# Two-part transformer forward pass with pooling, local attention, convolution and gated projections

A Trainium2 kernel in raw Bass, and a series of changes to it. Each change is traced through the code, then its result is given.

Sync loads weight panels into the two slots of `w_raw`, Pool splits each panel into `w_hi` and a remainder `w_lo`, and PE forms each panel's product from three matmuls per chunk and half into the PSUM tiles `ring`. ACT takes the activations, squares and roots, while DVE evacuates PSUM, normalises, takes the softmax maxima and adds the residuals. The first part is a hardware loop over `DEPTH` layers with pooling, rotary attention in three groups, a squared-ReLU feed-forward in four blocks and a gate. The second part is unrolled: a gated convolution of 31 taps, tiled attention through a softplus, two layer normalisations and the output projection. Semaphores with absolute counts, derived from panel, source and unit numbers, order all engines and also the instructions within one engine.

## The kernel

This version passes the check below. Parts that the changes do not touch are left out, as marked.

~~~python
import math
import numpy as np
import concourse.bass as bass
from concourse import mybir
F32 = mybir.dt.float32
F32R = mybir.dt.float32r
I32 = mybir.dt.int32
ALU = mybir.AluOpType
ACT = mybir.ActivationFunctionType
P = 128
KC = 8
S = 1024
HALF = 512
ROUND = 12582912.0
TWO_PI = 2.0 * math.pi
PI_A = 6.28125
PI_B = float(np.float32(np.round((TWO_PI - PI_A) * 2 ** 20) / 2 ** 20))
PI_C = float(np.float32(TWO_PI - PI_A - PI_B))
BIG = 1.0e30
W_IN, W_OUT, FFN, GATE = 0, 20, 28, 92
PANELS = 108
BLOCKS = 4
HN1, CAT, HN2, HID, PLE, HN3 = 0, 8, 16, 24, 56, 58
SOURCES = 66
COMBINE = 14
ROTARY_STEPS, FFN_STEPS = 24, 8
STEPS = ROTARY_STEPS + BLOCKS * FFN_STEPS
TABLE_SIN, TABLE_COS = 8, 10
UNITS = 32
GROUPS = 3
GLU, QKV, Z_ATT, G_ATT, Z_CONV, G_CONV, W_OUT2, PANELS2 = 0, 8, 20, 24, 40, 44, 60, 68
XN, ATT, CONV, MERGED = 0, 8, 12, 16
TAPS = 31
# ... lines 34 to 41 left out
SMALL = 11
CAP = 40.0
TILES = [(hd, half, kb, max(0, kb * P - half * HALF)) for hd in range(8) for half in range(2)
         for kb in range(4 * half + 3, -1, -1)]
DIAGONAL = [kb // 4 == half for _, half, kb, _ in TILES]
FIRST = [kb == 4 * half + 3 for _, half, kb, _ in TILES]
LAST = [kb == 0 for _, _, kb, _ in TILES]
GROUP = [2 * hd + half for hd, half, _, _ in TILES]
class Tally:
    def __init__(self, sem):
        self.sem, self.base, self.n = sem, 0, 0
    def at(self, base):
        self.base, self.n = base, 0
    def signal(self, ins):
        ins.then_inc(self.sem, 1)
        self.n += 1
    def wait(self, eng, back=0):
        eng.wait_ge(self.sem, self.base + self.n - back)
def in_pattern(x, g):
    if g == 1:
        return x.rearrange("p (n i r) -> p r n i", n=2, i=128, r=4)
    if g == 2:
        return x.rearrange("p (i r) -> p r i", i=64, r=16)
    return x
def like_pattern(x, g):
    if g == 1:
        return x.rearrange("p (r n i) -> p r n i", r=4, n=2, i=128)
    if g == 2:
        return x.rearrange("p (r i) -> p r i", r=16, i=64)
    return x
def has_prev(g, j):
    return (g == 0 and j > 0) or (g == 1 and j % 2 == 1)
def two_blocks(nc, x, p, positions, norm1, w_in, pool_w, pool_scale, w_out, norm2, w_up, w_down,
# ... lines 75 to 77 left out
    DEPTH = norm1.shape[0]
    N1, S1 = DEPTH * PANELS, DEPTH * SOURCES
    L1 = DEPTH * 3
    D = x.shape[2]
    SCALE = 64 ** -0.5
    ALPHA = 2 ** 0.25
    cursor = [-(-nc.sbuf_base // 64) * 64]
    def place(name, shape, dt=F32, at=None):
        size = 4 * int(np.prod(shape[1:]))
        offset = cursor[0] if at is None else at
        if at is None:
            cursor[0] += -(-size // 32) * 32
        return nc.alloc_sbuf_tensor_at(name, shape, dt, offset=offset)
    TILE = 4 * S
# ... lines 92 to 167 left out
    ring = [nc.alloc_psum_tensor(f"ring{i}", [P, S], F32) for i in range(2)]
    aux = [nc.alloc_psum_tensor(f"aux{i}", [P, S], F32) for i in range(2)]
# ... lines 170 to 195 left out
    table_step = sem("table_step")
    dve_step = sem("dve_step")
    summed = sem("summed")
    rstd_ready = sem("rstd_ready")
    rotated = sem("rotated")
    source_ready = sem("source_ready")
    masked = sem("masked")
    max_ready = sem("max_ready")
    probs_taken = sem("probs_taken")
    dve_weighed = sem("dve_weighed")
    mix_done = sem("mix_done")
    combined = sem("combined")
    gated = sem("gated")
# ... lines 209 to 214 left out
    attn_taken = sem("attn_taken")
    rows_taken = sem("rows_taken")
    shares_exped = sem("shares_exped")
    sigmoided = sem("sigmoided")
    normed = sem("normed")
    glued = sem("glued")
    convolved = sem("convolved")
    v2_taken = sem("v2_taken")
    v2_turned = sem("v2_turned")
    z_scored = sem("z_scored")
    z_summed = sem("z_summed")
    z_attended = sem("z_attended")
    z_capped = sem("z_capped")
# ... lines 228 to 237 left out
    ln_step = sem("ln_step")
    ln_squared = sem("ln_squared")
    ln_silued = sem("ln_silued")
    ln_summed = sem("ln_summed")
    ln_root = sem("ln_root")
    merging = sem("merging")
    y_turned = sem("y_turned")
    y_taken = sem("y_taken")
    N = dict(panels=PANELS, sources=SOURCES, norms=3, squares=24)
    w_in_d = w_in.rearrange("l (k p) f -> l p k f", p=P)
    w_out_d = w_out.rearrange("l (k p) f -> l p k f", p=P)
    w_up_d = w_up.rearrange("l (k p) f -> l p k f", p=P)
    w_down_d = w_down.rearrange("l (b k p) f -> l b p k f", p=P, k=KC)
    w_gate_d = w_gate.rearrange("l (k p) f -> l p k f", p=P)
    w_ple_d = w_ple.rearrange("l (k p) f -> l p k f", p=P)
    p_d = p.rearrange("l o (t q) c -> l (o q) t c", q=P)
    x_d = x.rearrange("o (t q) d -> (o q) t d", q=P)
    pool_w_d = pool_w.rearrange("l (c e) i o -> l c e i o", e=2)
    def settled(eng):
        eng.wait_ge(consts_made, 2)
    from contextlib import ExitStack
    ctx = ExitStack()
    ctx.enter_context(nc.allow_non_contiguous_dma(reason="gains go to one feature per partition"))
    block = ctx.enter_context(nc.Block())
    @block.sync
    def _(sp):
# ... lines 264 to 276 left out
        assert len(small_loads) == SMALL
        def panel(n, slot, src, kc=KC):
            sp.wait_ge(w_ready, n)
            sp.dma_start(w_raw[:, slot, 0:kc], src).then_inc(raw_loaded[slot], 16)
        with sp.Fori(0, DEPTH) as l:
            N0 = l * PANELS
# ... lines 283 to 285 left out
            sp.dma_start(pool_gain[:], pool_scale[l].rearrange("(k q) -> q k", q=P)).then_inc(gains_loaded, 16)
            sp.wait_ge(consts_made, 1)
            for c in range(2):
                for e in range(2):
# ... lines 290 to 305 left out
        for dst, src in small_loads:
            sp.dma_start(dst, src).then_inc(small_loaded, 16)
        w_in2_d = w_in_2[0].rearrange("(k q) f -> q k f", q=P)
        w_ap_d = w_att_proj_2[0].rearrange("(k q) f -> q k f", q=P)
        w_cp_d = w_conv_proj_2[0].rearrange("(k q) f -> q k f", q=P)
        w_out2_d = w_out_2[0].rearrange("(k q) f -> q k f", q=P)
        def panel2(m, src, f, kc=KC):
            panel(N1 + m - 1, m % 2, src[:, :, f * P:(f + 1) * P], kc)
        for f in range(4):
# ... lines 315 to 332 left out
            sp.wait_ge(y_taken, f + 1)
            sp.dma_start(out_d[:, :, f * P:f * P + P], y_out[:, :, f * P:f * P + P]).then_inc(out_stored, 16)
        sp.wait_ge(out_stored, 16 * KC)
    @block.gpsimd
    def _(pool):
        made = Tally(mix_step)
        def step(ins, alone=False):
            made.signal(ins)
            made.wait(pool)
            if alone:
                settled(pool)
        g = nc.gpsimd
        step(g.memset(pool_bd[:], 0.0))
        step(g.memset(small[:, 3:4], 1e-5))
        g.memset(small[:, 0:1], 1e-6).then_inc(consts_made, 1)
        step(g.memset(ident[:], 0.0))
        step(g.affine_select(out=ident[:], in_=ident[:], compare_op=ALU.not_equal, fill=1.0, base=0, pattern=[[-1, P]], channel_multiplier=1))
# ... lines 350 to 365 left out
        for c in range(2):
            for e in range(2):
                w = (2, 4, 8, 16)[2 * c + e]
                step(g.memset(small[64 * e:64 * e + 64, 1 + c:2 + c], 1.0 / w))
                for t in range(16):
                    ins = g.memset(first16[64 * e:64 * e + 64, c, t:t + 1], 1.0 / min(t + 1, w))
                step(ins)
        g.memset(neg_max[:], 0.0).then_inc(consts_made, 1)
        before = made.n
        def split(n, used, nth, slot, kc=KC):
            pool.wait_ge(raw_loaded[slot], nth)
            pool.wait_ge(panel_done, used)
            settled(pool)
            g.tensor_scalar(w_hi[:, slot, 0:kc], w_raw[:, slot, 0:kc], 1.0, None, ALU.mult).then_inc(w_hi_ready, 1)
            pool.wait_ge(w_hi_ready, n + 1)
            g.tensor_tensor(w_lo[:, slot, 0:kc], w_raw[:, slot, 0:kc], w_hi[:, slot, 0:kc].bitcast(F32), ALU.subtract).then_inc(w_ready, 1)
        MIX = 19
        with pool.Fori(0, DEPTH) as l:
            N0, R0 = l * PANELS, l * (PANELS * 8)
            def layer_split(f, b=0, kc=KC):
                split(N0 + b * 16 + f, N0 + b * 16 + max(f - 1, 0), R0 + b * 128 + 16 * (f // 2 + 1), f % 2, kc)
            for f in range(10):
                layer_split(f)
            made.at(before + l * MIX)
            pool.wait_ge(slot_free, N0 + 2)
            pool.wait_ge(v_turned, l * 6 + 2)
            settled(pool)
            def window(dst, src, w, part=slice(0, P)):
                step(g.tensor_copy(dst[part, 0:w], src[part, 0:w]), True)
                step(g.tensor_tensor(dst[part, w:S], src[part, w:S], src[part, 0:S - w], ALU.add), True)
            a, bb = mix[:, 0], mix[:, 1]
            top, low = slice(64, P), slice(0, 64)
            for c in range(2):
                window(a, pool_u[:, c], 1)
                if c == 1:
                    window(bb, a, 2)
                    window(a, bb, 4)
                window(bb, a, 2 if c == 0 else 8, top)
                step(g.tensor_copy(bb[low, :], a[low, :]), True)
                step(g.tensor_scalar(a[:, 16:S], bb[:, 16:S], small[:, 1 + c:2 + c], None, ALU.mult), True)
                step(g.tensor_tensor(a[:, 0:16], bb[:, 0:16], first16[:, c], ALU.mult), True)
                last = g.tensor_tensor(pool_u[:, c], a, pool_u[:, c], ALU.subtract)
                if c == 0:
                    step(last, True)
            last.then_inc(mix_done, 1)
            assert made.n == MIX
            for f in range(10, FFN):
                layer_split(f)
            with pool.Fori(0, BLOCKS) as b:
                for f in range(16):
                    layer_split(FFN + f, b)
            for f in range(8):
                layer_split(GATE + 2 * f)
                layer_split(GATE + 2 * f + 1, kc=2)
        def split2(m, kc=KC):
            split(N1 + m, N1 + m - 1, N1 * 8 + 16 * (m // 2 + 1), m % 2, kc)
        pool.wait_ge(attn_taken, DEPTH * GROUPS * UNITS // 2)
        g.memset(neg_tri[:], -1.0).then_inc(tri_made, 1)
        g.memset(neg_ones[:], -1.0).then_inc(tri_made, 1)
        pool.wait_ge(tri_made, 2)
        g.affine_select(out=neg_tri[:], in_=neg_tri[:], compare_op=ALU.is_ge, fill=0.0, base=0, pattern=[[-1, P]], channel_multiplier=1)\
            .then_inc(tri_made, 1)
        for m in range(Z_ATT):
            split2(m)
        d = 0
        for s in range(len(TILES) + 3):
            for i, buf, slots, cut in ((s - 1, soft, 4, z_soft_cut), (s - 2, stick, 2, z_weight_cut)):
                if 0 <= i < len(TILES) and DIAGONAL[i]:
                    pool.wait_ge(z_soft if buf is soft else z_weighed, i + 1)
                    o = buf[:, i % slots, TILES[i][3]:TILES[i][3] + P]
                    g.affine_select(out=o, in_=o, compare_op=ALU.is_ge, fill=0.0, base=-1, pattern=[[1, P]], channel_multiplier=-1)\
                        .then_inc(cut, 1)
        for m in range(Z_ATT, PANELS2):
            split2(m, 4 if (G_ATT <= m < Z_CONV or G_CONV <= m < W_OUT2) and m % 2 else KC)
    @block.tensor
    def _(pe):
        t = nc.tensor
        pe.wait_ge(consts_made, 2)
        def product(slot, src_hi, src_lo, kc, ready):
            for k in range(kc):
                pe.wait_ge(source_ready, ready + k + 1)
                for half in range(2):
                    cols = slice(half * HALF, half * HALF + HALF)
                    o = ring[slot][:, cols]
                    t.matmul(o, w_hi[:, slot, k], src_hi[:, k, cols], start=(k == 0), stop=False)
                    t.matmul(o, w_hi[:, slot, k], src_lo[:, k, cols], start=False, stop=False)
                    mm = t.matmul(o, w_lo[:, slot, k], src_hi[:, k, cols], start=False, stop=(k == kc - 1))
            return mm
        def panel(n, used, slot, src_hi, src_lo, ready, kc=KC):
            pe.wait_ge(w_ready, n + 1)
            pe.wait_ge(slot_free, used)
            product(slot, src_hi, src_lo, kc, ready).then_inc(panel_done, 1)
        def sum_squares(sumsq, n_summed, root):
            pe.wait_ge(summed, n_summed)
            pe.wait_ge(root_done, root)
            for half in range(2):
                mm = t.matmul(aux[0][:, half * HALF:half * HALF + HALF], ones[:], sumsq[:, half * HALF:half * HALF + HALF], start=True, stop=True)
            mm.then_inc(stat_done, 1)
# ... lines 464 to 471 left out
        with pe.Fori(0, DEPTH) as l:
            N0, S0 = l * PANELS, l * SOURCES
            A0 = l * (GROUPS * UNITS)
            def layer_panel(f, src_hi, src_lo, source, b=0, kc=KC):
                panel(N0 + b * 16 + f, N0 + b * 16 + max(f - 1, 0), f % 2, src_hi, src_lo, S0 + (b * 8 if source == HID else 0) + source, kc)
            def exchange(g, i):
                pe.wait_ge(slot_free, N0 + 2 + 6 * g + i + 1)
                pe.wait_ge(rotated, l * 12 + 4 * g + i)
                for half in range(2):
                    cols = slice(half * HALF, half * HALF + HALF)
                    mm = t.matmul(aux[1][:, cols], swap[:], qk[:, i, cols], start=True, stop=True)
                mm.then_inc(swapped, 1)
            def turn_v(g, i):
                pe.wait_ge(slot_free, N0 + 2 + 6 * g + 4 + i + 1)
                pe.wait_ge(v_taken, l * 6 + 2 * g + i)
                pe.wait_ge(attn_taken, l * (GROUPS * UNITS // 2) + g * UNITS // 2)
                for j in range(8):
                    mm = t.transpose(aux[0][:, j * P:j * P + P], v_feat[:, i, j * P:j * P + P], ident[:])
                mm.then_inc(v_turned, 1)
            def attention(g):
                A = A0 + g * UNITS
# ... lines 493 to 592 left out
        def panel2(m, src_hi, src_lo, source, kc=KC):
            panel(N1 + m, N1 + m - 1, m % 2, src_hi, src_lo, S1 + source, kc)
# ... lines 595 to 597 left out
        def turn_v2(i):
            pe.wait_ge(slot_free, N1 + QKV + 8 + i + 1)
            pe.wait_ge(v2_taken, i)
            for j in range(8):
                mm = t.transpose(aux[0][:, j * P:j * P + P], v2_feat[:, j * P:j * P + P], ident[:])
            mm.then_inc(v2_turned, 1)
# ... lines 604 to 610 left out
        def z_bank(i, col):
            return ring[i % 4 // 2][:, HALF * (i % 2) + col:HALF * (i % 2) + HALF]
# ... lines 613 to 646 left out
        def ln_sum(src, n):
            pe.wait_ge(ln_step, n)
            for half in range(2):
                mm = t.matmul(aux[1][:, half * HALF:half * HALF + HALF], ones[:], src[:, half * HALF:half * HALF + HALF], start=True, stop=True)
            mm.then_inc(ln_summed, 1)
# ... lines 652 to 676 left out
    def _(act):
# ... lines 678 to 682 left out
        def square(k, read, n_summed):
            act.wait_ge(*read)
            act.wait_ge(summed, n_summed)
            a.activation(aux[1][:], h[:, k], ACT.Square).then_inc(squared, 1)
        def root(n_stat, n_rstd):
            act.wait_ge(stat_done, n_stat)
            a.activation(rstd[:], aux[0][:], ACT.Sqrt, scale=1.0 / D, bias=small[:, 0:1]).then_inc(root_done, 1)
        for k in range(KC):
            square(k, (x_taken, k + 1), k)
        with act.Fori(0, DEPTH) as l:
            N0, S0 = l * PANELS, l * SOURCES
            A0 = l * (GROUPS * UNITS)
            def scaled(dst, gain):
                for k in range(KC):
                    a.activation(dst[:, k], h[:, k], ACT.Copy, scale=gain[:, k:k + 1]).then_inc(hi_ready, 1)
# ... lines 698 to 702 left out
            for g in range(GROUPS):
# ... lines 704 to 708 left out
                A = A0 + g * UNITS
                def take_outputs(pair):
# ... lines 711 to 720 left out
                    if g == 2:
                        src = src.rearrange("p (r i) -> p r i", r=2)
                    a.activation(dst, src, ACT.Copy).then_inc(attn_taken, 1)
                for u in range(UNITS):
                    c, j, e = u // 16, u // 2 % 8, u % 2
# ... lines 726 to 738 left out
            for i, where in enumerate((aux[0], aux[1], ring[0], ring[1], aux[0], aux[1])):
# ... lines 740 to 742 left out
                src = like_pattern(src, g)
                a.activation(in_pattern(dst, g), src, ACT.Copy).then_inc(rows_taken, 1)
            for g in range(GROUPS):
                act.wait_ge(combined, l * COMBINE + 2 + g + 1)
# ... lines 747 to 750 left out
            for f in range(8):
                square(f, (slot_free, N0 + W_OUT + f + 1), l * 24 + 8 + f)
            act.wait_ge(rstd_ready, l * 3 + 1)
            act.wait_ge(weights_spread, (l + 1) * 6)
            root(l * 3 + 2, l * 3 + 1)
            scaled(Q_hi, gains[:, 1])
            def hidden(b, f):
                act.wait_ge(dve_step, l * STEPS + ROTARY_STEPS + b * FFN_STEPS + f + 1)
                act.wait_ge(panel_done, N0 + b * 16 + (FFN + f + 1))
                a.activation(P_hi[:, f], tmp[:], ACT.Copy).then_inc(hi_ready, 1)
            with act.Fori(0, BLOCKS) as b:
                for f in range(8):
# ... lines 763 to 770 left out
            for f in range(8):
                act.wait_ge(slot_free, N0 + GATE + 2 * f + 1)
                a.activation(tmp[:], tmp[:], ACT.Sigmoid).then_inc(sigmoided, 1)
                square(f, (gated, l * 8 + f + 1), l * 24 + 24 + f)
        act.wait_ge(gated, 8 * DEPTH)
        act.wait_ge(panel_done, N1)
        root(L1 + 1, L1)
        for k in range(KC):
            act.wait_ge(normed, k + 1)
            a.activation(P_hi[:, k], h[:, k], ACT.Copy).then_inc(hi_ready, 1)
        def gate(m, col, func):
            act.wait_ge(slot_free, N1 + m)
            act.wait_ge(panel_done, N1 + m + 1)
            a.activation(tmp[:], ring[m % 2][:], func, bias=bias2[:, col:col + 1]).then_inc(slot_free, 1)
        act.wait_ge(small_loaded, 16 * SMALL)
        for f in range(4):
            m = GLU + 2 * f + 1
            act.wait_ge(panel_done, N1 + m + 1)
            act.wait_ge(slot_free, N1 + m - 1)
            a.activation(tmp[:], ring[1][:], ACT.Sigmoid, bias=bias2[:, 20 + f:21 + f]).then_inc(glued, 1)
        for i in range(4):
            act.wait_ge(v2_turned, i + 1)
            a.activation(v2[:, i].rearrange("p j c -> p (j c)"), aux[0][:], ACT.Copy).then_inc(v2_taken, 1)
        def z_cols(i):
            return slice(HALF * (i % 2) + TILES[i][3], HALF * (i % 2) + HALF)
        for s in range(len(TILES) + 4):
            i = s
            if i < len(TILES):
                x_ = soft[:, i % 4, TILES[i][3]:]
                act.wait_ge(z_capped, i + 1)
                a.activation(x_, x_, ACT.Exp).then_inc(z_exped, 1)
                act.wait_ge(z_exped, i + 1)
                a.activation(x_, x_, ACT.Ln, bias=1.0).then_inc(z_logged, 1)
            i = s - 2
            if 0 <= i < len(TILES):
# ... lines 806 to 816 left out
        def branch_high(f, source):
            act.wait_ge(branched, (f + 1) if source == ATT else 4 + f + 1)
            a.activation(branch_hi[:, f], (att2 if source == ATT else conv_out)[:, f], ACT.Copy).then_inc(hi_ready, 1)
        for f in range(4):
            gate(Z_ATT + f, 12 + f, ACT.Silu)
            branch_high(f, ATT)
        def ln_square(k, src, n):
            act.wait_ge(ln_step, n)
            a.activation(aux[1][:], src, ACT.Square).then_inc(ln_squared, 1)
        def ln_deviation(n, width):
            act.wait_ge(ln_summed, n)
            a.activation(rstd[:], aux[1][:], ACT.Sqrt, scale=1.0 / width, bias=small[:, 3:4]).then_inc(ln_root, 1)
        for f in range(8):
            gate(G_ATT + 2 * f, 28 + f, ACT.Sigmoid)
            if f == 7:
                for k in range(4):
                    ln_square(k, conv_out[:, k], LN_CENTRED1 + (3 + k if k else 0))
        ln_deviation(2, 512)
        for k in range(4):
            act.wait_ge(ln_step, LN_SCALED1 + k)
            a.activation(conv_out[:, k], conv_out[:, k], ACT.Silu, scale=conv_par[:, 1, k:k + 1], bias=conv_par[:, 2, k:k + 1]).then_inc(ln_silued, 1)
        for f in range(4):
            gate(Z_CONV + f, 24 + f, ACT.Silu)
            branch_high(f, CONV)
        for f in range(8):
            act.wait_ge(merging, f)
            gate(G_CONV + 2 * f, 36 + f, ACT.Sigmoid)
        for k in range(KC):
            act.wait_ge(merging, k + 1)
            a.activation(merged_hi[:, k], merged[:, k], ACT.Copy).then_inc(hi_ready, 1)
        for k in range(KC):
            ln_square(k, resid[:, k], LN_CENTRED2 + (7 + k if k else 0))
        ln_deviation(4, D)
        for k in range(KC):
            act.wait_ge(ln_step, LN_SCALED2 + k)
            a.activation(resid[:, k], resid[:, k], ACT.Identity, scale=out_par[:, 1, k:k + 1], bias=out_par[:, 2, k:k + 1]).then_inc(ln_silued, 1)
    @block.vector
    def _(dve):
        v = nc.vector
        t_step, d_step = Tally(table_step), Tally(dve_step)
        def step(tally, ins):
            tally.signal(ins)
            tally.wait(dve)
# ... lines 860 to 871 left out
        def take_y(k):
            dve.wait_ge(y_turned, k + 1)
            v.tensor_copy(y_out[:, :, k * P:k * P + P], ring[k % 2][:].rearrange("p (b c) -> p b c", b=8)).then_inc(y_taken, 1)
        def add_squares(sumsq, f, n_squared, n_summed):
            dve.wait_ge(squared, n_squared)
            if f == 0:
                v.tensor_copy(sumsq[:], aux[1][:]).then_inc(summed, 1)
            else:
                dve.wait_ge(summed, n_summed)
                v.tensor_tensor(sumsq[:], aux[1][:], sumsq[:], ALU.add).then_inc(summed, 1)
        for k in range(KC):
            dve.wait_ge(x_turned, k + 1)
# ... lines 884 to 889 left out
        with dve.Fori(0, DEPTH) as l:
# ... lines 891 to 893 left out
            def low_parts(hi, lo, gain, source, stat):
                for k in range(KC):
                    dve.wait_ge(hi_ready, S0 + source + k + 1)
                    if k == KC - 1:
                        dve.wait_ge(stat_done, stat)
                    v.scalar_tensor_tensor(lo[:, k], h[:, k], gain[:, k:k + 1], hi[:, k].bitcast(F32), ALU.mult, ALU.subtract)\
                        .then_inc(source_ready, 1)
            def invert_rms(n):
                dve.wait_ge(root_done, n)
                v.reciprocal(rstd[:], rstd[:]).then_inc(rstd_ready, 1)
                dve.wait_ge(rstd_ready, n)
                settled(dve)
            def low_part(lo, hi, src, source):
                dve.wait_ge(hi_ready, S0 + source + 1)
                v.tensor_tensor(lo, src, hi.bitcast(F32), ALU.subtract).then_inc(source_ready, 1)
            dve.wait_ge(gains_loaded, (l + 1) * (16 * 8))
            dve.wait_ge(panel_done, N0)
            dve.wait_ge(gated, l * 8)
            dve.wait_ge(summed, l * 24 + 8)
            low_parts(P_hi, P_lo, gains[:, 0], HN1, l * 3 + 1)
            invert_rms(l * 3 + 1)
            for f in range(2):
                dve.wait_ge(panel_done, N0 + f + 1)
                v.tensor_tensor(pool_u[:, f], ring[f][:], rstd[:], ALU.mult).then_inc(slot_free, 1)
            for g in range(GROUPS):
                if g == 1:
                    dve.wait_ge(mix_done, l + 1)
                for i in range(6):
                    n = 2 + 6 * g + i
# ... lines 923 to 926 left out
                    if 1 <= i <= 4:
# ... lines 928 to 934 left out
                        d_step.wait(dve)
                        v.tensor_tensor(qk[:, c], qk[:, c], tmp[:], ALU.add).then_inc(rotated, 1)
                A = A0 + g * UNITS
                dve.wait_ge(rotated, l * 12 + 4 * g + 4)
                def take_probs(u):
                    n = 2 * P if has_prev(g, u // 2 % 8) else P
                    dve.wait_ge(probs_turned, A + u + 1)
                    if u >= 2:
                        dve.wait_ge(attended, A + u - 1)
                    v.tensor_copy(tmp[:, HALF + 256 * (u % 2):HALF + 256 * (u % 2) + n], ring[1][:, HALF * (u % 2):HALF * (u % 2) + n])\
                        .then_inc(probs_taken, 1)
                for u in range(UNITS):
                    c, j, e = u // 16, u // 2 % 8, u % 2
                    col = row_max[:, g, j, 2 * c + e:2 * c + e + 1]
                    n = 2 * P if has_prev(g, j) else P
                    m = mask[:].rearrange("p b k -> p (b k)")[:, 2 * P - n:2 * P] if g < 2 else mask_pair[:]
                    dve.wait_ge(scored, A + u + 1)
                    if u >= 2:
                        dve.wait_ge(probs_turned, A + u - 1)
                    settled(dve)
                    v.tensor_tensor_reduce(out=tmp[:, 256 * (u % 2):256 * (u % 2) + n], in0=ring[0][:, HALF * (u % 2):HALF * (u % 2) + n],
                                           in1=m, scale=1.0, scalar=-3.0e38, op0=ALU.add, op1=ALU.max, accum_out=col).then_inc(masked, 1)
                    dve.wait_ge(masked, A + u + 1)
                    v.tensor_scalar(neg_max[:, u % 2:u % 2 + 1], col, -SCALE, None, ALU.mult).then_inc(max_ready, 1)
                    if u >= 2:
                        take_probs(u - 2)
                take_probs(UNITS - 2)
                take_probs(UNITS - 1)
            dve.wait_ge(panel_done, N0 + 20)
            for c in range(2):
                dve.wait_ge(hi_ready, S0 + CAT + c + 1)
                v.scalar_tensor_tensor(P_lo[:, c], ring[c][:], pool_gain[:, c:c + 1], P_hi[:, c].bitcast(F32), ALU.mult, ALU.subtract)\
                    .then_inc(source_ready, 1)
            C = Tally(combined)
            C.at(l * COMBINE)
            def comb(ins, last=True):
                C.signal(ins)
                if last:
                    C.wait(dve)
# ... lines 974 to 996 left out
            def residual(n, f):
                dve.wait_ge(panel_done, n + 1)
                v.tensor_tensor(h[:, f], ring[f % 2][:], h[:, f], ALU.add).then_inc(slot_free, 1)
            for f in range(8):
                residual(N0 + W_OUT + f, f)
                if f >= 1:
                    add_squares(sumsq_Q, f - 1, l * 24 + 8 + f, l * 24 + 8 + f - 1)
            add_squares(sumsq_Q, 7, l * 24 + 16, l * 24 + 15)
            dve.wait_ge(slot_free, N0 + FFN)
            low_parts(Q_hi, Q_lo, gains[:, 1], HN2, l * 3 + 2)
            invert_rms(l * 3 + 2)
            assert d_step.n == ROTARY_STEPS
            def up(b, f):
                dve.wait_ge(panel_done, N0 + b * 16 + (FFN + f + 1))
                v.scalar_tensor_tensor(tmp[:], ring[f % 2][:], 0.0, rstd[:], ALU.max, ALU.mult).then_inc(slot_free, 1)
                dve.wait_ge(slot_free, N0 + b * 16 + (FFN + f + 1))
                at = l * STEPS + ROTARY_STEPS + b * FFN_STEPS
                v.tensor_tensor(tmp[:], tmp[:], tmp[:], ALU.mult).then_inc(dve_step, 1)
                dve.wait_ge(dve_step, at + f + 1)
                dve.wait_ge(hi_ready, S0 + b * 8 + (HID + f + 1))
                v.tensor_tensor(P_lo[:, f], tmp[:], P_hi[:, f].bitcast(F32), ALU.subtract).then_inc(source_ready, 1)
                dve.wait_ge(source_ready, S0 + b * 8 + (HID + f + 1))
            with dve.Fori(0, BLOCKS - 1) as b:
# ... lines 1020 to 1032 left out
            for c in range(2):
                low_part(P_lo[:, c], P_hi[:, c], ring[c][:], PLE + c)
            dve.wait_ge(p_turned, (l + 1) * 2)
            low_parts(Q_hi, Q_lo, gains[:, 2], HN3, l * 3 + 3)
            invert_rms(l * 3 + 3)
            for f in range(8):
                dve.wait_ge(panel_done, N0 + GATE + 2 * f + 1)
                if f >= 1:
                    dve.wait_ge(gated, l * 8 + f)
                v.tensor_tensor(tmp[:], ring[0][:], rstd[:], ALU.mult).then_inc(slot_free, 1)
                dve.wait_ge(sigmoided, l * 8 + f + 1)
                dve.wait_ge(panel_done, N0 + GATE + 2 * f + 2)
                v.tensor_tensor(tmp[:], ring[1][:], tmp[:], ALU.mult).then_inc(slot_free, 1)
                dve.wait_ge(slot_free, N0 + GATE + 2 * f + 2)
                v.tensor_tensor(h[:, f], h[:, f], tmp[:], ALU.add).then_inc(gated, 1)
                if f >= 1:
                    add_squares(sumsq_P, f - 1, l * 24 + 24 + f, l * 24 + 24 + f - 1)
            add_squares(sumsq_P, 7, l * 24 + 32, l * 24 + 31)
        dve.wait_ge(const_loaded, 16 * 3)
        dve.wait_ge(gated, 8 * DEPTH)
        invert_rms(L1 + 1)
        def low_part2(lo, hi, src, source):
            dve.wait_ge(hi_ready, S1 + source + 1)
            v.tensor_tensor(lo, src, hi.bitcast(F32), ALU.subtract).then_inc(source_ready, 1)
        for k in range(KC):
            v.scalar_tensor_tensor(h[:, k], h[:, k], final_gain[:, k:k + 1], rstd[:], ALU.mult, ALU.mult).then_inc(normed, 1)
            if k >= 1:
                dve.wait_ge(normed, k)
                low_part2(P_lo[:, k - 1], P_hi[:, k - 1], h[:, k - 1], XN + k - 1)
        dve.wait_ge(normed, KC)
        dve.wait_ge(stat_done, L1 + 1)
        low_part2(P_lo[:, 7], P_hi[:, 7], h[:, 7], XN + 7)
        dve.wait_ge(small_loaded, 16 * SMALL)
        dve.wait_ge(source_ready, S1 + 8)
        for f in range(4):
            dve.wait_ge(panel_done, N1 + GLU + 2 * f + 1)
            v.tensor_scalar(conv_in[:, f], ring[0][:], bias2[:, 16 + f:17 + f], None, ALU.add).then_inc(slot_free, 1)
            dve.wait_ge(slot_free, N1 + GLU + 2 * f + 1)
            dve.wait_ge(glued, f + 1)
            v.tensor_tensor(conv_in[:, f], conv_in[:, f], tmp[:], ALU.mult).then_inc(slot_free, 1)
        dve.wait_ge(slot_free, N1 + QKV)
        conv = Tally(convolved)
        todo = [(w, c) for w in range(TAPS - 1, -1, -1) for c in range(4)]
        def convolve(n):
            for w, c in todo[:n]:
                tap, shift = taps[:, c, w:w + 1], TAPS - 1 - w
                if shift == 0:
                    ins = v.tensor_scalar(conv_out[:, c], conv_in[:, c], tap, conv_par[:, 0, c:c + 1], ALU.mult, ALU.add)
                else:
                    conv.wait(dve, 3)
                    ins = v.scalar_tensor_tensor(conv_out[:, c, shift:], conv_in[:, c, 0:S - shift], tap, conv_out[:, c, shift:], ALU.mult, ALU.add)
                conv.signal(ins)
            del todo[:n]
        for i in range(12):
            dve.wait_ge(panel_done, N1 + QKV + i + 1)
            if i < 8:
                dst = (q2 if i < 4 else k2)[:, i % 4]
                v.tensor_scalar(dst, ring[i % 2][:], bias2[:, i:i + 1], SCALE if i < 4 else 1.0, ALU.add, ALU.mult).then_inc(slot_free, 1)
            else:
                dve.wait_ge(v2_turned, i - 8)
                v.tensor_scalar(v2_feat[:], ring[i % 2][:], bias2[:, i:i + 1], None, ALU.add).then_inc(slot_free, 1)
            convolve(7)
        dve.wait_ge(slot_free, N1 + Z_ATT)
        later_sums = Tally(z_later)
        for s in range(len(TILES) + 2):
            i = s
            if i < len(TILES):
# ... lines 1100 to 1103 left out
                col = TILES[i][3]
                v.tensor_scalar(soft[:, i % 4, col:], ring[i % 4 // 2][:, HALF * (i % 2) + col:HALF * (i % 2) + HALF], CAP, None, ALU.min).then_inc(z_capped, 1)
            i = s - 1
            if 0 <= i < len(TILES):
                dve.wait_ge(z_logged, i + 1)
                col = TILES[i][3]
                v.tensor_tensor(soft[:, i % 4, col:], ring[i % 4 // 2][:, HALF * (i % 2) + col:HALF * (i % 2) + HALF], soft[:, i % 4, col:], ALU.max).then_inc(z_soft, 1)
            i = s - 2
            if 0 <= i < len(TILES) and not LAST[i]:
# ... lines 1113 to 1119 left out
                later_sums.wait(dve)
                if FIRST[i]:
                    later_sums.signal(v.tensor_copy(new[:, col:], x_[:, col:]))
                else:
                    before = TILES[i - 1][3]
                    if before > col:
                        v.tensor_copy(new[:, col:before], x_[:, col:before])
                    later_sums.signal(v.tensor_tensor(new[:, before:], old[:, before:], x_[:, before:], ALU.add))
        def branch(m, f, src, source):
            dve.wait_ge(slot_free, N1 + m + 1)
            v.tensor_tensor(src[:, f], src[:, f], tmp[:], ALU.mult).then_inc(branched, 1)
            dve.wait_ge(branched, (f + 1) if source == ATT else 4 + f + 1)
            low_part2(branch_lo[:, f], branch_hi[:, f], src[:, f], source + f)
# ... lines 1133 to 1136 left out
        ln = Tally(ln_step)
        def ln_do(ins, wait=True):
            ln.signal(ins)
            if wait:
                ln.wait(dve)
        def centre(src, chunks, width, n):
            dve.wait_ge(ln_summed, n)
            ln_do(v.tensor_scalar(spare[:], aux[1][:], 1.0 / width, None, ALU.mult))
            for k in range(chunks):
                ln_do(v.tensor_tensor(src[:, k], src[:, k], spare[:], ALU.subtract), k == chunks - 1)
        def add_ln_squares(chunks, first, squares):
            for k in range(chunks):
                dve.wait_ge(ln_squared, squares + k + 1)
                if k == 0:
                    ln_do(v.tensor_copy(stat_sum[:], aux[1][:]))
                else:
                    ln_do(v.tensor_tensor(stat_sum[:], aux[1][:], stat_sum[:], ALU.add))
        for f in range(8):
            m = G_ATT + 2 * f
            dve.wait_ge(slot_free, N1 + m + 1)
            dve.wait_ge(panel_done, N1 + m + 2)
            v.tensor_tensor(merged[:, f], ring[1][:], tmp[:], ALU.mult).then_inc(slot_free, 1)
            if f < 4:
                convolve(4)
            if f == 4:
                assert not todo
                conv.wait(dve)
                ln_do(v.tensor_tensor(stat_sum[:], conv_out[:, 0], conv_out[:, 1], ALU.add))
# ... lines 1165 to 1172 left out
        def invert_deviation(n):
            dve.wait_ge(ln_root, n)
            ln_do(v.reciprocal(rstd[:], rstd[:]))
        invert_deviation(1)
        for k in range(4):
            ln_do(v.tensor_tensor(conv_out[:, k], conv_out[:, k], rstd[:], ALU.mult), False)
        assert ln.n == LN_SCALED1 + 3
        for f in range(4):
            dve.wait_ge(ln_silued, f + 1)
            branch(Z_CONV + f, f, conv_out, CONV)
        for f in range(8):
            m = G_CONV + 2 * f
            dve.wait_ge(slot_free, N1 + m + 1)
            dve.wait_ge(panel_done, N1 + m + 2)
            v.scalar_tensor_tensor(tmp[:], ring[1][:], out_par[:, 0, f:f + 1], tmp[:], ALU.add, ALU.mult).then_inc(slot_free, 1)
            dve.wait_ge(slot_free, N1 + m + 2)
            v.tensor_tensor(merged[:, f], merged[:, f], tmp[:], ALU.add).then_inc(merging, 1)
        for k in range(KC):
            low_part2(merged_lo[:, k], merged_hi[:, k], merged[:, k], MERGED + k)
        dve.wait_ge(source_ready, S1 + MERGED + 8)
        for f in range(8):
            dve.wait_ge(panel_done, N1 + W_OUT2 + f + 1)
            v.scalar_tensor_tensor(resid[:, f], P_hi[:, f].bitcast(F32), ALPHA, ring[f % 2][:], ALU.mult, ALU.add).then_inc(slot_free, 1)
            dve.wait_ge(slot_free, N1 + W_OUT2 + f + 1)
            ln_do(v.scalar_tensor_tensor(resid[:, f], P_lo[:, f].bitcast(F32), ALPHA, resid[:, f], ALU.mult, ALU.add))
            if f == 0:
# ... lines 1199 to 1213 left out
_INS = ["x", "p", "positions", "norm1", "w_in", "pool_w", "pool_scale", "w_out", "norm2", "w_up", "w_down", "norm3",
        "w_gate", "w_ple", "final_norm", "w_in_2", "b_in_2", "conv_w_2", "conv_b_2", "conv_ln_g_2", "conv_ln_b_2",
        "w_att_proj_2", "w_conv_proj_2", "b_conv_proj_2", "w_out_2", "ln_g_2", "ln_b_2"]
def rotary_rates():
    rot, half = 16, 8
    inv = np.float32(500000.0) ** (-np.arange(0, rot, 2, dtype=np.float32) / np.float32(rot))
    r = np.zeros((2, 64), np.float32)
    r[:, 0:half], r[:, half:rot] = -inv, inv
    return r.reshape(P, 1)
def kernel(**inputs):
# ... lines 1224 to 1227 left out
    for name in _INS:
        a = np.ascontiguousarray(inputs[name])
        arrays[f"in_{name}"] = a
        args.append(nc.dram_tensor(f"in_{name}", a.shape, mybir.dt.from_np(a.dtype), kind="ExternalInput").ap())
    arrays["rates"] = rotary_rates()
    args.append(nc.dram_tensor("rates", (P, 1), F32, kind="ExternalInput").ap())
    out = nc.dram_tensor("out", (1, S, P * KC), F32, kind="ExternalOutput").ap()
# ... lines 1235 to 1238 left out
~~~

## The check

Each version is built for the chip and then run in the instruction-level simulator with its race detector on. The run must end, and the outputs must be finite and agree with the reference within bounds. A version can fail by a data race (a PSUM bank conflict among them), a semaphore race, a deadlock, NaN or inf, wrong values, a read of memory that it has not written, or a refusal by the build. The simulator fills memory that was never written with NaN and refuses most reads of bytes that still belong to an earlier tile.

## Change 1, to the kernel above

~~~diff
--- before.py
+++ after.py
@@ -218,6 +218,7 @@
     sigmoided = sem("sigmoided")
     normed = sem("normed")
     glued = sem("glued")
+    conv_ready = sem("conv_ready")
     convolved = sem("convolved")
     v2_taken = sem("v2_taken")
     v2_turned = sem("v2_turned")
@@ -253,8 +254,6 @@
     p_d = p.rearrange("l o (t q) c -> l (o q) t c", q=P)
     x_d = x.rearrange("o (t q) d -> (o q) t d", q=P)
     pool_w_d = pool_w.rearrange("l (c e) i o -> l c e i o", e=2)
-    def settled(eng):
-        eng.wait_ge(consts_made, 2)
     from contextlib import ExitStack
     ctx = ExitStack()
     ctx.enter_context(nc.allow_non_contiguous_dma(reason="gains go to one feature per partition"))
@@ -336,11 +335,9 @@
     @block.gpsimd
     def _(pool):
         made = Tally(mix_step)
-        def step(ins, alone=False):
+        def step(ins):
             made.signal(ins)
             made.wait(pool)
-            if alone:
-                settled(pool)
         g = nc.gpsimd
         step(g.memset(pool_bd[:], 0.0))
         step(g.memset(small[:, 3:4], 1e-5))
@@ -375,7 +372,6 @@
         def split(n, used, nth, slot, kc=KC):
             pool.wait_ge(raw_loaded[slot], nth)
             pool.wait_ge(panel_done, used)
-            settled(pool)
             g.tensor_scalar(w_hi[:, slot, 0:kc], w_raw[:, slot, 0:kc], 1.0, None, ALU.mult).then_inc(w_hi_ready, 1)
             pool.wait_ge(w_hi_ready, n + 1)
             g.tensor_tensor(w_lo[:, slot, 0:kc], w_raw[:, slot, 0:kc], w_hi[:, slot, 0:kc].bitcast(F32), ALU.subtract).then_inc(w_ready, 1)
@@ -389,10 +385,9 @@
             made.at(before + l * MIX)
             pool.wait_ge(slot_free, N0 + 2)
             pool.wait_ge(v_turned, l * 6 + 2)
-            settled(pool)
             def window(dst, src, w, part=slice(0, P)):
-                step(g.tensor_copy(dst[part, 0:w], src[part, 0:w]), True)
-                step(g.tensor_tensor(dst[part, w:S], src[part, w:S], src[part, 0:S - w], ALU.add), True)
+                step(g.tensor_copy(dst[part, 0:w], src[part, 0:w]))
+                step(g.tensor_tensor(dst[part, w:S], src[part, w:S], src[part, 0:S - w], ALU.add))
             a, bb = mix[:, 0], mix[:, 1]
             top, low = slice(64, P), slice(0, 64)
             for c in range(2):
@@ -401,12 +396,12 @@
                     window(bb, a, 2)
                     window(a, bb, 4)
                 window(bb, a, 2 if c == 0 else 8, top)
-                step(g.tensor_copy(bb[low, :], a[low, :]), True)
-                step(g.tensor_scalar(a[:, 16:S], bb[:, 16:S], small[:, 1 + c:2 + c], None, ALU.mult), True)
-                step(g.tensor_tensor(a[:, 0:16], bb[:, 0:16], first16[:, c], ALU.mult), True)
+                step(g.tensor_copy(bb[low, :], a[low, :]))
+                step(g.tensor_scalar(a[:, 16:S], bb[:, 16:S], small[:, 1 + c:2 + c], None, ALU.mult))
+                step(g.tensor_tensor(a[:, 0:16], bb[:, 0:16], first16[:, c], ALU.mult))
                 last = g.tensor_tensor(pool_u[:, c], a, pool_u[:, c], ALU.subtract)
                 if c == 0:
-                    step(last, True)
+                    step(last)
             last.then_inc(mix_done, 1)
             assert made.n == MIX
             for f in range(10, FFN):
@@ -902,7 +897,6 @@
                 dve.wait_ge(root_done, n)
                 v.reciprocal(rstd[:], rstd[:]).then_inc(rstd_ready, 1)
                 dve.wait_ge(rstd_ready, n)
-                settled(dve)
             def low_part(lo, hi, src, source):
                 dve.wait_ge(hi_ready, S0 + source + 1)
                 v.tensor_tensor(lo, src, hi.bitcast(F32), ALU.subtract).then_inc(source_ready, 1)
@@ -951,7 +945,6 @@
                     dve.wait_ge(scored, A + u + 1)
                     if u >= 2:
                         dve.wait_ge(probs_turned, A + u - 1)
-                    settled(dve)
                     v.tensor_tensor_reduce(out=tmp[:, 256 * (u % 2):256 * (u % 2) + n], in0=ring[0][:, HALF * (u % 2):HALF * (u % 2) + n],
                                            in1=m, scale=1.0, scalar=-3.0e38, op0=ALU.add, op1=ALU.max, accum_out=col).then_inc(masked, 1)
                     dve.wait_ge(masked, A + u + 1)
~~~

The change removes the helper `settled` and every wait on `consts_made` made through it on Pool and DVE, and adds an unused semaphore `conv_ready`. Two things are to be checked: whether Pool's memset of `neg_max` is still ordered before DVE's first write of it through other semaphores, and whether each Pool instruction in `split` and `window` is ordered after the writes it depends on by its remaining waits.

Pool's `g.memset(neg_max[:], 0.0).then_inc(consts_made, 1)` makes the second increment of `consts_made`, and PE's stream opens with `pe.wait_ge(consts_made, 2)`. Each panel's last matmul raises `panel_done`. In layer 0 DVE waits for `panel_done` at 1 and 2 before the two `pool_u` products, and its first `v.tensor_scalar(neg_max[:, u % 2:u % 2 + 1], ...)` stands after them. The chain from Pool through PE to DVE orders both writes, and with them every constant that Pool wrote ahead of that memset.

In `split`, `raw_loaded[slot]` covers the load. `panel_done` at `used`, at least n - 1, covers panel n - 2, the slot's last user. The subtraction waits for `w_hi_ready` at `n + 1`.

In the pooling loop `slot_free` at `N0 + 2` covers `pool_u`, and `step` still waits on `mix_step` after each of 8 + 11 = 19 signalled instructions, the value of `MIX`. The `small` memsets read there were stepped earlier, and so was the last of each sixteen `first16` memsets, which Pool's cores finish after the fifteen ahead of it in their queue. Only the memset of `neg_max` came after them, and Pool never reads `neg_max`, so the removed waits ordered nothing that Pool needs.

Verdict: it passes the check.

Result: the version passed the check.

## Change 2, on top of change 1

~~~diff
--- before.py
+++ after.py
@@ -242,6 +242,7 @@
     ln_summed = sem("ln_summed")
     ln_root = sem("ln_root")
     merging = sem("merging")
+    ln_pad = sem("ln_pad")
     y_turned = sem("y_turned")
     y_taken = sem("y_taken")
     N = dict(panels=PANELS, sources=SOURCES, norms=3, squares=24)
@@ -427,7 +428,7 @@
             for i, buf, slots, cut in ((s - 1, soft, 4, z_soft_cut), (s - 2, stick, 2, z_weight_cut)):
                 if 0 <= i < len(TILES) and DIAGONAL[i]:
                     pool.wait_ge(z_soft if buf is soft else z_weighed, i + 1)
-                    o = buf[:, i % slots, TILES[i][3]:TILES[i][3] + P]
+                    o = buf[:, i % slots, 0:P]
                     g.affine_select(out=o, in_=o, compare_op=ALU.is_ge, fill=0.0, base=-1, pattern=[[1, P]], channel_multiplier=-1)\
                         .then_inc(cut, 1)
         for m in range(Z_ATT, PANELS2):
@@ -781,7 +782,7 @@
         for f in range(4):
             m = GLU + 2 * f + 1
             act.wait_ge(panel_done, N1 + m + 1)
-            act.wait_ge(slot_free, N1 + m - 1)
+            act.wait_ge(conv_ready, f)
             a.activation(tmp[:], ring[1][:], ACT.Sigmoid, bias=bias2[:, 20 + f:21 + f]).then_inc(glued, 1)
         for i in range(4):
             act.wait_ge(v2_turned, i + 1)
@@ -825,7 +826,7 @@
             gate(G_ATT + 2 * f, 28 + f, ACT.Sigmoid)
             if f == 7:
                 for k in range(4):
-                    ln_square(k, conv_out[:, k], LN_CENTRED1 + (3 + k if k else 0))
+                    ln_square(k, conv_out[:, k], LN_CENTRED1 + 1 * k)
         ln_deviation(2, 512)
         for k in range(4):
             act.wait_ge(ln_step, LN_SCALED1 + k)
@@ -834,13 +835,12 @@
             gate(Z_CONV + f, 24 + f, ACT.Silu)
             branch_high(f, CONV)
         for f in range(8):
-            act.wait_ge(merging, f)
             gate(G_CONV + 2 * f, 36 + f, ACT.Sigmoid)
         for k in range(KC):
-            act.wait_ge(merging, k + 1)
+            act.wait_ge(merging, 8 + k + 1)
             a.activation(merged_hi[:, k], merged[:, k], ACT.Copy).then_inc(hi_ready, 1)
         for k in range(KC):
-            ln_square(k, resid[:, k], LN_CENTRED2 + (7 + k if k else 0))
+            ln_square(k, resid[:, k], LN_CENTRED2 + k)
         ln_deviation(4, D)
         for k in range(KC):
             act.wait_ge(ln_step, LN_SCALED2 + k)
@@ -1062,8 +1062,9 @@
             v.tensor_scalar(conv_in[:, f], ring[0][:], bias2[:, 16 + f:17 + f], None, ALU.add).then_inc(slot_free, 1)
             dve.wait_ge(slot_free, N1 + GLU + 2 * f + 1)
             dve.wait_ge(glued, f + 1)
-            v.tensor_tensor(conv_in[:, f], conv_in[:, f], tmp[:], ALU.mult).then_inc(slot_free, 1)
-        dve.wait_ge(slot_free, N1 + QKV)
+            v.tensor_tensor(conv_in[:, f], conv_in[:, f], tmp[:], ALU.mult).then_inc(conv_ready, 1)
+            dve.wait_ge(conv_ready, f + 1)
+            v.memset(neg_max[:, 0:1], 0.0).then_inc(slot_free, 1)
         conv = Tally(convolved)
         todo = [(w, c) for w in range(TAPS - 1, -1, -1) for c in range(4)]
         def convolve(n):
@@ -1116,7 +1117,7 @@
                 else:
                     before = TILES[i - 1][3]
                     if before > col:
-                        v.tensor_copy(new[:, col:before], x_[:, col:before])
+                        v.tensor_copy(new[:, col:before], x_[:, col:before]).then_inc(ln_pad, 1)
                     later_sums.signal(v.tensor_tensor(new[:, before:], old[:, before:], x_[:, before:], ALU.add))
         def branch(m, f, src, source):
             dve.wait_ge(slot_free, N1 + m + 1)
@@ -1148,7 +1149,9 @@
             m = G_ATT + 2 * f
             dve.wait_ge(slot_free, N1 + m + 1)
             dve.wait_ge(panel_done, N1 + m + 2)
-            v.tensor_tensor(merged[:, f], ring[1][:], tmp[:], ALU.mult).then_inc(slot_free, 1)
+            v.tensor_tensor(merged[:, f], ring[1][:], tmp[:], ALU.mult).then_inc(merging, 1)
+            dve.wait_ge(merging, f + 1)
+            v.memset(neg_max[:, 0:1], 0.0).then_inc(slot_free, 1)
             if f < 4:
                 convolve(4)
             if f == 4:
@@ -1173,13 +1176,16 @@
         for f in range(4):
             dve.wait_ge(ln_silued, f + 1)
             branch(Z_CONV + f, f, conv_out, CONV)
+        dve.wait_ge(merging, 8)
         for f in range(8):
             m = G_CONV + 2 * f
             dve.wait_ge(slot_free, N1 + m + 1)
             dve.wait_ge(panel_done, N1 + m + 2)
-            v.scalar_tensor_tensor(tmp[:], ring[1][:], out_par[:, 0, f:f + 1], tmp[:], ALU.add, ALU.mult).then_inc(slot_free, 1)
-            dve.wait_ge(slot_free, N1 + m + 2)
+            v.scalar_tensor_tensor(tmp[:], ring[1][:], out_par[:, 0, f:f + 1], tmp[:], ALU.add, ALU.mult).then_inc(gated, 1)
+            dve.wait_ge(gated, 8 * DEPTH + f + 1)
             v.tensor_tensor(merged[:, f], merged[:, f], tmp[:], ALU.add).then_inc(merging, 1)
+            dve.wait_ge(merging, 8 + f + 1)
+            v.memset(neg_max[:, 0:1], 0.0).then_inc(slot_free, 1)
         for k in range(KC):
             low_part2(merged_lo[:, k], merged_hi[:, k], merged[:, k], MERGED + k)
         dve.wait_ge(source_ready, S1 + MERGED + 8)
~~~

The change moves the `affine_select` window to columns `0:P`, rewrites the `ln_square` wait counts, and re-signals the GLU and merge products through `conv_ready`, `merging` and `gated`. Two things are to be checked: whether the selected columns of `soft` and `stick` are the diagonal block of each tile, and whether each `ln_square` overwrites `aux[1]` only after `add_ln_squares` has read the previous square.

The first entry of `TILES` is head 0, half 0, `kb` 3, so its column is 3 * 128 = 384 and `DIAGONAL[0]` is true. For that tile DVE's `min` and `max` write `soft[:, 0, 384:]`, and ACT's `Exp` and `Ln` work in place on the same columns. Pool waits for `z_soft` at 1 and runs `affine_select` with `in_=o`, now `soft[:, 0, 0:128]`. Slot 0 has held only tile 0, so nothing has written those columns through `soft`, and the simulator refuses the read. A chip would cut the wrong columns and leave the diagonal block 384:512 whole.

The `ln_square` counts hold a second fault. In the version it starts from, square 1 waited for `LN_CENTRED1 + 4`: three more subtractions of `centre`, then the copy that reads square 0. `LN_CENTRED1 + 1` is reached by a subtraction, so ACT may overwrite `aux[1]` before that copy reads it. These squares follow the tile loop in ACT's stream, so the select is met first.

Verdict: it reads memory that it has not written, or goes out of bounds.

Result: the version read memory that it had not written, or went out of bounds.

~~~text
RuntimeError: Attempt to read data for sbuf tensor soft_109 (id: 66) accessed memory that's potentially conflicting with
  - rope_c_59 (line 90, 
~~~

## Change 3, to the kernel above

~~~diff
--- before.py
+++ after.py
@@ -401,12 +401,12 @@
                     window(bb, a, 2)
                     window(a, bb, 4)
                 window(bb, a, 2 if c == 0 else 8, top)
-                step(g.tensor_copy(bb[low, :], a[low, :]), True)
-                step(g.tensor_scalar(a[:, 16:S], bb[:, 16:S], small[:, 1 + c:2 + c], None, ALU.mult), True)
-                step(g.tensor_tensor(a[:, 0:16], bb[:, 0:16], first16[:, c], ALU.mult), True)
+                step(g.tensor_tensor(bb[low, :], a[low, :], ones[low, 0:1].broadcast_to([64, S]), ALU.mult))
+                step(g.tensor_tensor(a[:, 16:S], bb[:, 16:S], small[:, 1 + c:2 + c].broadcast_to([P, S - 16]), ALU.mult))
+                step(g.tensor_tensor(a[:, 0:16], bb[:, 0:16], first16[:, c], ALU.mult))
                 last = g.tensor_tensor(pool_u[:, c], a, pool_u[:, c], ALU.subtract)
                 if c == 0:
-                    step(last, True)
+                    step(last)
             last.then_inc(mix_done, 1)
             assert made.n == MIX
             for f in range(10, FFN):
~~~

The change replaces one `tensor_copy` and one `tensor_scalar` in Pool's pooling loop with `tensor_tensor` multiplies by broadcast operands, and drops some `settled` waits. Two things are to be checked: whether `ones` holds finished, correctly typed 1.0 values when Pool reads it, and whether the `broadcast_to` views of `ones` and `small` supply the same per-partition factor across the whole output.

`ones` is the stationary operand in `sum_squares`, and `root` scales the total by `1.0 / D` into a mean square, so its entries are 1.0. Its partner `sumsq` is read on DVE without the `.bitcast(F32)` that `w_hi` needs, so the pair is ordinary F32. The matmul on `ones` raises `stat_done`. DVE waits for it at `l * 3 + 1` in `low_parts`, then raises `slot_free` with the two `pool_u` products, and Pool waits for `slot_free` at `N0 + 2`. Pool therefore reads `ones` after PE has already used it.

`ones[low, 0:1]` spans partitions 0 to 63, as `bb[low, :]` and `a[low, :]` do, and repeats one column 1024 times. `small[:, 1 + c:2 + c]` holds `1.0 / w` per partition and repeats over 1008 columns, the width of `a[:, 16:S]`. Multiplying by 1.0 copies, and the old `tensor_scalar` used the same column.

`step` still waits after every instruction it signals, and the count stays 19. The dropped `settled` waits repeat the one that still stands ahead of the chunk loop, so `consts_made` has already reached 2 there.

Verdict: it passes the check.

Result: the version passed the check.

## Change 4, on top of change 1

This one passes the check and is taken as given; some later changes start from it.

~~~diff
--- before.py
+++ after.py
@@ -199,6 +199,7 @@
     rstd_ready = sem("rstd_ready")
     rotated = sem("rotated")
     source_ready = sem("source_ready")
+    cleared = sem("cleared")
     masked = sem("masked")
     max_ready = sem("max_ready")
     probs_taken = sem("probs_taken")
@@ -218,7 +219,6 @@
     sigmoided = sem("sigmoided")
     normed = sem("normed")
     glued = sem("glued")
-    conv_ready = sem("conv_ready")
     convolved = sem("convolved")
     v2_taken = sem("v2_taken")
     v2_turned = sem("v2_turned")
@@ -369,10 +369,11 @@
                 step(ins)
         g.memset(neg_max[:], 0.0).then_inc(consts_made, 1)
         before = made.n
+        one = ones[:, 0:1].rearrange("p (a b) -> p a b", a=1)
         def split(n, used, nth, slot, kc=KC):
             pool.wait_ge(raw_loaded[slot], nth)
             pool.wait_ge(panel_done, used)
-            g.tensor_scalar(w_hi[:, slot, 0:kc], w_raw[:, slot, 0:kc], 1.0, None, ALU.mult).then_inc(w_hi_ready, 1)
+            g.tensor_tensor(w_hi[:, slot, 0:kc], w_raw[:, slot, 0:kc], one.broadcast_to([P, kc, P]), ALU.mult).then_inc(w_hi_ready, 1)
             pool.wait_ge(w_hi_ready, n + 1)
             g.tensor_tensor(w_lo[:, slot, 0:kc], w_raw[:, slot, 0:kc], w_hi[:, slot, 0:kc].bitcast(F32), ALU.subtract).then_inc(w_ready, 1)
         MIX = 19
@@ -386,7 +387,7 @@
             pool.wait_ge(slot_free, N0 + 2)
             pool.wait_ge(v_turned, l * 6 + 2)
             def window(dst, src, w, part=slice(0, P)):
-                step(g.tensor_copy(dst[part, 0:w], src[part, 0:w]))
+                step(g.tensor_tensor(dst[part, 0:w], src[part, 0:w], ones[part, 0:w], ALU.mult))
                 step(g.tensor_tensor(dst[part, w:S], src[part, w:S], src[part, 0:S - w], ALU.add))
             a, bb = mix[:, 0], mix[:, 1]
             top, low = slice(64, P), slice(0, 64)
@@ -396,8 +397,8 @@
                     window(bb, a, 2)
                     window(a, bb, 4)
                 window(bb, a, 2 if c == 0 else 8, top)
-                step(g.tensor_copy(bb[low, :], a[low, :]))
-                step(g.tensor_scalar(a[:, 16:S], bb[:, 16:S], small[:, 1 + c:2 + c], None, ALU.mult))
+                step(g.tensor_tensor(bb[low, :], a[low, :], ones[low, 0:1].broadcast_to([64, S]), ALU.mult))
+                step(g.tensor_tensor(a[:, 16:S], bb[:, 16:S], small[:, 1 + c:2 + c].broadcast_to([P, S - 16]), ALU.mult))
                 step(g.tensor_tensor(a[:, 0:16], bb[:, 0:16], first16[:, c], ALU.mult))
                 last = g.tensor_tensor(pool_u[:, c], a, pool_u[:, c], ALU.subtract)
                 if c == 0:
@@ -896,7 +897,6 @@
             def invert_rms(n):
                 dve.wait_ge(root_done, n)
                 v.reciprocal(rstd[:], rstd[:]).then_inc(rstd_ready, 1)
-                dve.wait_ge(rstd_ready, n)
             def low_part(lo, hi, src, source):
                 dve.wait_ge(hi_ready, S0 + source + 1)
                 v.tensor_tensor(lo, src, hi.bitcast(F32), ALU.subtract).then_inc(source_ready, 1)
@@ -907,6 +907,7 @@
             low_parts(P_hi, P_lo, gains[:, 0], HN1, l * 3 + 1)
             invert_rms(l * 3 + 1)
             for f in range(2):
+                dve.wait_ge(rstd_ready, l * 3 + 1)
                 dve.wait_ge(panel_done, N0 + f + 1)
                 v.tensor_tensor(pool_u[:, f], ring[f][:], rstd[:], ALU.mult).then_inc(slot_free, 1)
             for g in range(GROUPS):
@@ -942,15 +943,15 @@
                     col = row_max[:, g, j, 2 * c + e:2 * c + e + 1]
                     n = 2 * P if has_prev(g, j) else P
                     m = mask[:].rearrange("p b k -> p (b k)")[:, 2 * P - n:2 * P] if g < 2 else mask_pair[:]
-                    dve.wait_ge(scored, A + u + 1)
                     if u >= 2:
-                        dve.wait_ge(probs_turned, A + u - 1)
+                        take_probs(u - 2)
+                    else:
+                        dve.wait_ge(scored, A + u + 1)
+                        v.memset(neg_max[:, u:u + 1], 0.0).then_inc(cleared, 1)
                     v.tensor_tensor_reduce(out=tmp[:, 256 * (u % 2):256 * (u % 2) + n], in0=ring[0][:, HALF * (u % 2):HALF * (u % 2) + n],
                                            in1=m, scale=1.0, scalar=-3.0e38, op0=ALU.add, op1=ALU.max, accum_out=col).then_inc(masked, 1)
                     dve.wait_ge(masked, A + u + 1)
                     v.tensor_scalar(neg_max[:, u % 2:u % 2 + 1], col, -SCALE, None, ALU.mult).then_inc(max_ready, 1)
-                    if u >= 2:
-                        take_probs(u - 2)
                 take_probs(UNITS - 2)
                 take_probs(UNITS - 1)
             dve.wait_ge(panel_done, N0 + 20)
@@ -1000,6 +1001,7 @@
             invert_rms(l * 3 + 2)
             assert d_step.n == ROTARY_STEPS
             def up(b, f):
+                dve.wait_ge(rstd_ready, l * 3 + 2)
                 dve.wait_ge(panel_done, N0 + b * 16 + (FFN + f + 1))
                 v.scalar_tensor_tensor(tmp[:], ring[f % 2][:], 0.0, rstd[:], ALU.max, ALU.mult).then_inc(slot_free, 1)
                 dve.wait_ge(slot_free, N0 + b * 16 + (FFN + f + 1))
@@ -1029,6 +1031,7 @@
             low_parts(Q_hi, Q_lo, gains[:, 2], HN3, l * 3 + 3)
             invert_rms(l * 3 + 3)
             for f in range(8):
+                dve.wait_ge(rstd_ready, l * 3 + 3)
                 dve.wait_ge(panel_done, N0 + GATE + 2 * f + 1)
                 if f >= 1:
                     dve.wait_ge(gated, l * 8 + f)
@@ -1044,6 +1047,7 @@
         dve.wait_ge(const_loaded, 16 * 3)
         dve.wait_ge(gated, 8 * DEPTH)
         invert_rms(L1 + 1)
+        dve.wait_ge(rstd_ready, L1 + 1)
         def low_part2(lo, hi, src, source):
             dve.wait_ge(hi_ready, S1 + source + 1)
             v.tensor_tensor(lo, src, hi.bitcast(F32), ALU.subtract).then_inc(source_ready, 1)
~~~

## Change 5, on top of change 4

~~~diff
--- before.py
+++ after.py
@@ -369,11 +369,10 @@
                 step(ins)
         g.memset(neg_max[:], 0.0).then_inc(consts_made, 1)
         before = made.n
-        one = ones[:, 0:1].rearrange("p (a b) -> p a b", a=1)
         def split(n, used, nth, slot, kc=KC):
             pool.wait_ge(raw_loaded[slot], nth)
             pool.wait_ge(panel_done, used)
-            g.tensor_tensor(w_hi[:, slot, 0:kc], w_raw[:, slot, 0:kc], one.broadcast_to([P, kc, P]), ALU.mult).then_inc(w_hi_ready, 1)
+            g.tensor_scalar(w_hi[:, slot, 0:kc], w_raw[:, slot, 0:kc], 1.0, None, ALU.mult).then_inc(w_hi_ready, 1)
             pool.wait_ge(w_hi_ready, n + 1)
             g.tensor_tensor(w_lo[:, slot, 0:kc], w_raw[:, slot, 0:kc], w_hi[:, slot, 0:kc].bitcast(F32), ALU.subtract).then_inc(w_ready, 1)
         MIX = 19
~~~

The change writes `w_hi` in `split` with a `tensor_scalar` multiply by 1.0 in place of the broadcast `tensor_tensor`, and deletes the view `one`. Two things are to be checked: whether `w_hi` receives the rounded values for which `w_lo` is the matching remainder, and whether the code that remains on Pool needs no name `one`.

The new `g.tensor_scalar` reads the same `w_raw[:, slot, 0:kc]` and writes the same `w_hi[:, slot, 0:kc]` as the product it replaces. A factor of 1.0 leaves every fp32 value unchanged in either form, so the only rounding is the conversion to the type of `w_hi` on the write. Pool then waits for `w_hi_ready` at `n + 1` and subtracts `w_hi[:, slot, 0:kc].bitcast(F32)`, the value as stored. `w_lo` is therefore the remainder of exactly what PE reads from `w_hi`. The waits on `raw_loaded[slot]` and `panel_done` still stand ahead, and the instruction still adds one to `w_hi_ready`.

`one` was a view of column 0 of `ones`, and its definition issued no instruction. Its single reader was the replaced line in `split`. Below the deleted line, `window` names `ones[part, 0:w]` and the pooling loop names `ones[low, 0:1]`, both the full tile `ones`. `layer_split` and `split2` pass only panel numbers, counts, slots and `kc`. No remaining line looks up `one`, so the build meets no missing name.

Verdict: it passes the check.

Result: the version passed the check.

## Change 6, on top of change 1

~~~diff
--- before.py
+++ after.py
@@ -199,6 +199,7 @@
     rstd_ready = sem("rstd_ready")
     rotated = sem("rotated")
     source_ready = sem("source_ready")
+    cleared = sem("cleared")
     masked = sem("masked")
     max_ready = sem("max_ready")
     probs_taken = sem("probs_taken")
@@ -218,7 +219,6 @@
     sigmoided = sem("sigmoided")
     normed = sem("normed")
     glued = sem("glued")
-    conv_ready = sem("conv_ready")
     convolved = sem("convolved")
     v2_taken = sem("v2_taken")
     v2_turned = sem("v2_turned")
@@ -386,7 +386,7 @@
             pool.wait_ge(slot_free, N0 + 2)
             pool.wait_ge(v_turned, l * 6 + 2)
             def window(dst, src, w, part=slice(0, P)):
-                step(g.tensor_copy(dst[part, 0:w], src[part, 0:w]))
+                step(g.tensor_tensor(dst[part, 0:w], src[part, 0:w], ones[part, 0:w], ALU.mult))
                 step(g.tensor_tensor(dst[part, w:S], src[part, w:S], src[part, 0:S - w], ALU.add))
             a, bb = mix[:, 0], mix[:, 1]
             top, low = slice(64, P), slice(0, 64)
@@ -825,7 +825,7 @@
             gate(G_ATT + 2 * f, 28 + f, ACT.Sigmoid)
             if f == 7:
                 for k in range(4):
-                    ln_square(k, conv_out[:, k], LN_CENTRED1 + (3 + k if k else 0))
+                    ln_square(k, conv_out[:, k], LN_CENTRED1 + 1 * k)
         ln_deviation(2, 512)
         for k in range(4):
             act.wait_ge(ln_step, LN_SCALED1 + k)
@@ -840,7 +840,7 @@
             act.wait_ge(merging, k + 1)
             a.activation(merged_hi[:, k], merged[:, k], ACT.Copy).then_inc(hi_ready, 1)
         for k in range(KC):
-            ln_square(k, resid[:, k], LN_CENTRED2 + (7 + k if k else 0))
+            ln_square(k, resid[:, k], LN_CENTRED2 + k)
         ln_deviation(4, D)
         for k in range(KC):
             act.wait_ge(ln_step, LN_SCALED2 + k)
@@ -942,9 +942,11 @@
                     col = row_max[:, g, j, 2 * c + e:2 * c + e + 1]
                     n = 2 * P if has_prev(g, j) else P
                     m = mask[:].rearrange("p b k -> p (b k)")[:, 2 * P - n:2 * P] if g < 2 else mask_pair[:]
-                    dve.wait_ge(scored, A + u + 1)
                     if u >= 2:
-                        dve.wait_ge(probs_turned, A + u - 1)
+                        take_probs(u - 2)
+                    else:
+                        dve.wait_ge(scored, A + u + 1)
+                        v.memset(neg_max[:, u:u + 1], 0.0).then_inc(cleared, 1)
                     v.tensor_tensor_reduce(out=tmp[:, 256 * (u % 2):256 * (u % 2) + n], in0=ring[0][:, HALF * (u % 2):HALF * (u % 2) + n],
                                            in1=m, scale=1.0, scalar=-3.0e38, op0=ALU.add, op1=ALU.max, accum_out=col).then_inc(masked, 1)
                     dve.wait_ge(masked, A + u + 1)
~~~

The change adds a `take_probs(u - 2)` call before the reduction, limits the `scored` wait to the first two units, multiplies by `ones` in `window`, and lowers the `ln_square` wait counts. Two things are to be checked: whether `probs_taken` rises once per unit as its waiters count, and whether each `ln_square` writes `aux[1]` only after `add_ln_squares` has read the previous square.

`take_probs` copies one unit's probabilities into one of two 256-column windows of `tmp` and raises `probs_taken`. The new call `take_probs(u - 2)` stands ahead of `tensor_tensor_reduce`, and the old call after the `neg_max` scaling is still there. Thirty iterations now copy twice, so with the last two units a group raises `probs_taken` 62 times, while `A` advances by `UNITS`, 32.

At u = 2 of group 0 the first call fills `tmp[:, 512:640]` with unit 0, and its increment hands those bytes to the reader that `attended` counts. The second call writes the same bytes again. For unit 0 it waits only for `probs_turned` at `A + 1`, already reached, because the `attended` wait applies from unit 2 on and then asks only for the unit two before. Nothing orders the second write after the read of the first copy, a race on `tmp`.

The lowered `ln_square` counts are a second fault: square 1 no longer waits for the copy of square 0 out of `aux[1]`. They follow the layer loop, so `tmp` is met first.

Verdict: it fails with a data race.

Result: the version failed with a data race.

~~~text
RaceCondition: Single-core race (core 0)
WRITE(tmp_58) without proper synchronization with prior op READ(tmp_58) which is PE instruction #481, but this WRITE is only synchronized with PE instructions through #478.
Prior Instruction I-2819 :  PE Matmult wait:S[probs_taken]>=R[PE_tmp_2806] out=[dt.float32@aux0_set:[[1024, 64], [1, 128]]] in=[dt.float32@tmp_58_set+512:[[1024, 128], [1, 128]], dt.float32@v_tok_82_set:[[2048, 128], [1, 64]]] start_tensor_calc=True stop_tensor_calc=True tile_size=(128, 64) tile_position=(0, 0)  update:S[attended]++1
Current Instruction I-13432 : DVE TensorCopy wait:S[probs_turned]>=R[DVE_tmp_13410] out=[dt.float32@tmp_58_set+512:[[1024, 128], [1, 128]]] in=[dt.float32@ring1_set:[[1024, 128], [1, 128]]]  update:S[probs_taken]++1
~~~

## Change 7, on top of change 4

~~~diff
--- before.py
+++ after.py
@@ -947,7 +947,7 @@
                         take_probs(u - 2)
                     else:
                         dve.wait_ge(scored, A + u + 1)
-                        v.memset(neg_max[:, u:u + 1], 0.0).then_inc(cleared, 1)
+                        v.memset(col, 0.0).then_inc(cleared, 1)
                     v.tensor_tensor_reduce(out=tmp[:, 256 * (u % 2):256 * (u % 2) + n], in0=ring[0][:, HALF * (u % 2):HALF * (u % 2) + n],
                                            in1=m, scale=1.0, scalar=-3.0e38, op0=ALU.add, op1=ALU.max, accum_out=col).then_inc(masked, 1)
                     dve.wait_ge(masked, A + u + 1)
~~~

The change makes the `memset` issued for the first two units of each group clear `col`, a column of `row_max`, instead of a column of `neg_max`. Two things are to be checked: whether the `memset` of `col` is ordered before the `accum_out` write of `tensor_tensor_reduce` to the same bytes, and whether writes to `neg_max` stay ordered against its earlier accesses without that `memset`.

For u = 0 of group 0, `col` is `row_max[:, 0, 0, 0:1]`. DVE waits for `scored` at `A + 1`, then issues `v.memset(col, 0.0).then_inc(cleared, 1)`. The next DVE instruction is `tensor_tensor_reduce` with `accum_out=col`, a write of the same column. No line waits for `cleared`, and the wait for `masked` comes only after the reduction. Two writes to the same bytes thus stand next to each other with no semaphore between them. The Trainium skill's VectorE page says that the drain between DVE instructions is no data-visibility fence, so issue order does not serve as that wait. The detector finds a data race on `row_max` at the first unit.

`neg_max` loses one writer. The remaining `v.tensor_scalar(neg_max[:, u % 2:u % 2 + 1], ...)` still follows `dve.wait_ge(masked, A + u + 1)`. From unit 2 on it also follows `take_probs(u - 2)`, and in a later group it follows the previous group's `take_probs(UNITS - 1)`. Removing the memset adds no access there, so that place holds and the conflict on `col` decides.

Verdict: it fails with a data race.

Result: the version failed with a data race.

~~~text
RaceCondition: Single-core race (core 0)
WRITE(row_max_74) without proper synchronization with prior op WRITE(row_max_74) which is DVE instruction #56, but this WRITE is only synchronized with DVE instructions through #55.
Prior Instruction I-13414 : DVE Memset wait:S[scored]>=R[DVE_tmp_13411] out=[dt.float32@row_max_74_set:[[96, 128], [1, 1]]] mode=Const constant=0  update:S[cleared]++1
Current Instruction I-13415 : DVE TENSOR_TENSOR_REDUCE_ADD_MAX out=[dt.float32@tmp_58_set:[[1024, 128], [1, 128]], dt.float32@row_max_74_set:[[96, 128], [1, 1]]] in=[dt.float32@ring0_set:[[1024, 128], [1, 128]], dt.float32@mask_64_set+128:[[256, 128], [1, 128]], -300000000000000000000000000000000000000, 1] isa_opcode=174 verify=True op_name=TENSOR_TENSOR_REDUCE_ADD_MAX rd1_en=True subdim=0 shape=CustomDveShape.TTSS imm2=0.0 row=1 perf_max=0 stateful=False 
~~~
